# A change to a kernel

A Trainium2 kernel in raw Bass. Each change is traced through the code before it is run; then its result is given, and at the end why.

## The inputs

From the reference program:

~~~python
D_MODEL = 1024
BATCH = 1
SEQ = 128
DEPTH = 2
DEC_BATCH = 1
DEC_SEQ = 512
PAST_LEN = 128
GRID_W = 64
H_A = 4
D_A = 64
H_B = 4
D_B = 128
CONV_K = 5
CHUNK = 64
H_C = 4
D_C = 128
WIN_R = 8
WIN_C = 16
N_EXPERTS = 16
D_EXPERT = 1024
EC_FACTOR = 2
Q_BLOCK = 128
ROPE_BASE = 10000.0
EPS = 1e-6
NEG = -1e30
W_A = H_A * 2 * D_A
W_B = H_B * D_B
W_C = H_C * D_C
SPLIT_SIZES = (W_A, W_A, W_A,
               W_B, W_B, W_B, W_B,
               2 * H_B, 2 * H_B,
               W_C, W_C, W_C,
               D_MODEL, D_MODEL, D_MODEL)
D_IN = 3 * W_A + 4 * W_B + 4 * H_B + 3 * W_C + 3 * D_MODEL
kernel_name = 'hybrid_diffusion_prefix_trunk_step'
_drawn_inputs = setup_inputs
def setup_inputs(seed: int = 0) -> dict:
    key = jax.random.key(seed)
    keys = iter(jax.random.split(key, 40))
    def nrm(shape, scale):
        return jax.random.normal(next(keys), shape, jnp.float32) * scale
    D = D_MODEL
    dt = jnp.exp(jax.random.uniform(next(keys), (DEPTH, 2, H_B), jnp.float32, math.log(1e-3), math.log(1e-1)))
    return {
        'x_prompt': nrm((BATCH, SEQ, D), 1.0),
        'x_sample': nrm((DEC_BATCH, DEC_SEQ, D), 1.0),
        'c': nrm((DEC_BATCH, D), 1.0),
        'cache_diff_k': nrm((DEC_BATCH, DEPTH, PAST_LEN, H_A, 2 * D_A), 1.0),
        'cache_diff_v': nrm((DEC_BATCH, DEPTH, PAST_LEN, H_A, 2 * D_A), 1.0),
        'cache_na_k': nrm((DEC_BATCH, DEPTH, PAST_LEN, H_C, D_C), 1.0),
        'cache_na_v': nrm((DEC_BATCH, DEPTH, PAST_LEN, H_C, D_C), 1.0),
        'state_delta': nrm((DEC_BATCH, DEPTH, 2, H_B, D_B, D_B), 0.1),
        'c_ctx': nrm((D,), 1.0),
        'w_ada': nrm((DEPTH, D, 6 * D), 0.5 * D ** -0.5),
        'b_ada': nrm((DEPTH, 6 * D), 0.02),
        'g_norm1': 1.0 + nrm((DEPTH, D), 0.02),
        'g_norm2': 1.0 + nrm((DEPTH, D), 0.02),
        'w_in': nrm((DEPTH, D, D_IN), D ** -0.5),
        'conv_w': nrm((DEPTH, CONV_K, 3 * W_B), CONV_K ** -0.5),
        'a_log': jnp.log(jax.random.uniform(next(keys), (DEPTH, 2, H_B), jnp.float32, 1.0, 16.0)),
        'dt_bias': jnp.log(jnp.expm1(dt)),
        'g_onorm': 1.0 + nrm((DEPTH, D_B), 0.02),
        'lam_qk': nrm((DEPTH, 4, D_A), 0.1),
        'g_subln': 1.0 + nrm((DEPTH, 2 * D_A), 0.02),
        'rpb': nrm((DEPTH, H_C, 2 * WIN_R - 1, 2 * WIN_C - 1), 0.1),
        'w_br_a': nrm((DEPTH, W_A, D), W_A ** -0.5),
        'w_br_b': nrm((DEPTH, W_B, D), W_B ** -0.5),
        'w_br_c': nrm((DEPTH, W_C, D), W_C ** -0.5),
        'w_out': nrm((DEPTH, D, D), D ** -0.5),
        'w_router': nrm((DEPTH, D, N_EXPERTS), D ** -0.5),
        'w_e_gate': nrm((DEPTH, N_EXPERTS, D, D_EXPERT), D ** -0.5),
        'w_e_up': nrm((DEPTH, N_EXPERTS, D, D_EXPERT), D ** -0.5),
        'w_e_down': nrm((DEPTH, N_EXPERTS, D_EXPERT, D), D_EXPERT ** -0.5),
        'g_final': 1.0 + nrm((D,), 0.02),
    }
def setup_inputs(seed=0):
    import zlib
    import numpy as np
    out = dict(_drawn_inputs(seed))
    spreads = {}
    factors = {'cache_na_k': 3.719,
     'cache_na_v': 3.182,
     'state_delta': 3.342,
     'g_norm2': 6.615,
     'g_onorm': 8.0,
     'g_subln': 8.0,
     'rpb': 64.0,
     'g_final': 8.555}
    for name, (base, spread) in spreads.items():
        noise = np.random.default_rng([zlib.crc32(name.encode()), seed]).standard_normal(out[name].shape)
        drawn = base * np.exp(spread * noise) if base else spread * noise
        out[name] = __import__('jax').numpy.asarray(drawn.astype(out[name].dtype))
    for name, factor in factors.items():
        out[name] = (out[name] * factor).astype(out[name].dtype)
    return out
~~~

## The kernel

This version passes the check below. Parts that the changes do not touch are left out, as marked.

~~~python
import math
from contextlib import ExitStack
import numpy as np
import concourse.bass as bass
from concourse import mybir
F32 = mybir.dt.float32
U32 = mybir.dt.uint32
ALU = mybir.AluOpType
ACT = mybir.ActivationFunctionType
AX = mybir.AxisListType.X
P = 128
D = 1024
KD = D // P
# ... lines 14 to 37 left out
RING = 3
# ... lines 39 to 43 left out
UNITS_OF = dict(ada=0, fm=5, tm=5, br=5, late=0)
# ... lines 45 to 48 left out
for _s in [("va", 0), ("kc", 0), ("qc", 0), ("vc", 0), ("qa", 0), ("ka", 0)] + [("g" + b, i) for b in "ab" for i in (0, 1)]:
    if _a < 12:
        FILL += [("ada", _a), _s] + [("fold", _a)] * (_a % 4 == 3)
# ... lines 52 to 54 left out
SPILLED = [_f for _f in FILL if _f[0] not in ("ada", "fold")]
PLAN = [("ada", a) for a in range(4)] + [("qb", 0), ("kb", 0), ("vb", 0), ("zb", 0)]
PLAN += [_f for _f in FILL if _f[0] != "fold"] + LATE
PLAN += [("br" + b, i) for b in BRANCHES for i in (0, 1)] + [("wo", 0), ("wo", 1)]
def kind_of(name):
    return "ada" if name == "ada" else "late" if name == "gc" else "tm" if name in ("va", "vc") else "br" if name.startswith("br") else "fm"
CHUNK_AT, UNIT_AT = {}, {}
_u = 0
for _c, (_n, _i) in enumerate(PLAN):
    CHUNK_AT[_n, _i], UNIT_AT[_n, _i] = _c, _u
    _u += UNITS_OF[kind_of(_n)]
# ... lines 66 to 77 left out
MOE_DONE = {_m: _q + 1 + sum(_part == "d1" for _, _part in MOE[:_q + 1]) for _q, _m in enumerate(MOE)}
# ... lines 79 to 89 left out
def slot_of(c):
    l, q = c // LAYER_CHUNKS, c % LAYER_CHUNKS
    if q < PRE_CHUNKS:
        return q % RING, l * (PRE_CHUNKS // RING + NMOE // MRING) + q // RING + 1
    s, n = (q - PRE_CHUNKS) % MRING, (q - PRE_CHUNKS) // MRING + 1
    if s == RING:
        return s, l * (NMOE // MRING) + n
    return s, (l + 1) * (PRE_CHUNKS // RING) + l * (NMOE // MRING) + n
# ... lines 98 to 112 left out
def chunk_no(l, name, i=0):
    return l * LAYER_CHUNKS + CHUNK_AT[name, i]
def chunk_used(c):
    l, q = c // LAYER_CHUNKS, c % LAYER_CHUNKS
    if q < PRE_CHUNKS:
        name, i = PLAN[q]
        if name == "ada":
            return "ada_computed", ada_no(l, i) + 1
        if kind_of(name) == "late":
# ... lines 122 to 124 left out
        return "unit_computed", unit_no(l, name, i) + UNITS_OF[kind_of(name)]
# ... lines 126 to 133 left out
def constants():
# ... lines 135 to 145 left out
    for qt in (0, 1, NTS - 1):
# ... lines 147 to 149 left out
        masks.append(np.where((w >= cs) & (w < cs + WIN_C), 0.0, NEG))
# ... lines 151 to 156 left out
    ang = (pos[p // 32, :] * inv[p % quarter][:, None]).astype(np.float32)
    sign = np.where((p // quarter) % 2 == 0, -1.0, 1.0)[:, None]
    put("cos", np.cos(ang))
    put("sin", np.sin(ang) * sign)
    put("eps", np.full((P, 1), EPS))
# ... lines 162 to 181 stand in the diff
    unit = next(at)
    left = unit[3]
    for gap, n in GAPS.items():
        out[gap] = []
        for _ in range(n):
# ... lines 187 to 189 left out
            if left == 0:
                out[gap].append(unit[:3])
                unit = next(at, None)
# ... lines 193 to 201 left out
    out, at = {}, 0
# ... lines 203 to 242 left out
class Chain:
    def __init__(self, eng, sem):
        self.eng, self.sem, self.n = eng, sem, 0
    def mark(self, ins):
        ins.then_inc(self.sem, 1)
# ... lines 248 to 253 stand in the diff
def build(nc, A, O):
    with ExitStack() as ctx:
        sig = Signals(nc, ctx)
        def sb(name, words):
            return ctx.enter_context(nc.sbuf_tensor(name, [P, words], F32))
        xT = sb("xT", KD * T)[:, :].rearrange("p (k t) -> p k t", k=KD)
        hT = sb("hT", KD * T)[:, :].rearrange("p (k t) -> p k t", k=KD)
        ring = sb("ring", RING * 4096)[:, :].rearrange("p (s w) -> p s w", s=RING)
        ring = [ring[:, s, :] for s in range(RING)]
# ... lines 263 to 266 left out
        ccol = sb("ccol", 8 * KD + 6)
# ... lines 268 to 281 left out
        def at(off, shape):
            n = int(np.prod(shape))
            v = arena[:, off:off + n]
            if len(shape) == 2:
                v = v.rearrange("p (a b) -> p a b", a=shape[0])
            if len(shape) == 3:
                v = v.rearrange("p (a b c) -> p a b c", a=shape[0], b=shape[1])
            return v
# ... lines 290 to 305 left out
        lrow = [arena[:, 19968 + 1280 * i:21248 + 1280 * i] for i in range(2)]
        xl = arena[:, 22528:23808]
        GB, gL, gE = [[at(23808 + 1024 * a + 512 * i, (H, P)) for i in range(2)] for a in range(3)]
        XB, gN, gAT = GB[0:2], gL[0:2], gE[0:2]
        for a, bufs in enumerate((GB, gL, gE)):
            bufs += [at(19968 + 1024 * a + 512 * i, (H, P)) for i in range(2)]
# ... lines 312 to 317 stand in the diff
        ctok = [at(15360 + 1024 * i, (H, P)) for i in range(2)]
        cval = [at(15872 + 1024 * i, (H, P)) for i in range(2)]
        ckT = at(17408, (H, P))
        prob = [at(17920 + 1280 * i, (2, T)) for i in range(2)]
        comb = [at(20480 + 512 * i, (TS,)) for i in range(2)]
        combx = [at(21504 + 512 * i, (NTS, P)) for i in range(2)]
# ... lines 324 to 340 left out
        ring.append(at(15872, (4096,)))
# ... lines 342 to 358 left out
        W = [work[:, 512 * i:512 * i + 512] for i in range(6)]
# ... lines 360 to 410 left out
        def _(sp):
            def slot_free(c):
                if c == PRE_CHUNKS + RING or c == LAYER_CHUNKS + PRE_CHUNKS + RING:
                    sp.wait_ge(sig["rows_moved"], 16 * (MOVES * (c // LAYER_CHUNKS) + NT + 1))
                elif c >= RING:
                    name, value = chunk_used(slot_before(c))
                    sp.wait_ge(sig[name], value)
            def load(c, src, words=4096, n=512):
                slot_free(c)
                s = slot_of(c)[0]
                sp.dma_start(ring[s][:, 0:words].rearrange("p (k n) -> p k n", n=n), src)\
                    .then_inc(sig[f"chunk{s}_loaded"], 16)
            for l in range(DEPTH):
                def load_plan(q):
                    name, i = PLAN[q]
                    c = chunk_no(l, name, i)
                    if name == "ada":
# ... lines 428 to 430 left out
                    elif name == "wo":
                        load(c, A["w_out"][l].rearrange("(k p) n -> p k n", p=P)[:, :, 512 * i:512 * i + 512])
                    elif name.startswith("br"):
# ... lines 434 to 437 left out
                def store_plan(q):
# ... lines 439 to 442 left out
                    for j in range(5):
                        n = stage_no(name, i, j)
                        if n in ROTATED_AT:
                            continue
                        sp.wait_ge(sig["unit_emptied"], unit_no(l, name, i, j) + 1)
                        if kind_of(name) == "tm":
                            dst = to[:, 512 * j:512 * j + 512]
                        elif j:
# ... lines 451 to 494 left out
                sp.wait_ge(sig["mod_ready"], 6 * (l + 1))
# ... lines 496 to 525 left out
                for g in range(2, 6):
# ... lines 527 to 530 left out
                    back(flat(gsig[g]), "g" + BRANCHES[g // 2], g % 2, f"gate{g % 2}_loaded")
# ... lines 532 to 544 left out
        def _(pool):
# ... lines 546 to 548 left out
            for l in range(DEPTH):
# ... lines 550 to 572 left out
                def load_sums(m):
                    d, t = PAIRS[m]
                    pool.dma_start(GB[m % NBUF].rearrange("p h c -> p (h c)"),
                                   gscr[l, H * P * (NT * d + t):H * P * (NT * d + t + 1)].partition_broadcast(P))\
                        .then_inc(sig[f"sums{m % NBUF}_loaded"], 16)
# ... lines 578 to 612 left out
                for p in range(NG // 2):
                    for r, (name, j) in enumerate(ROTATED):
                        if ROTATED_IN[r] != p:
                            continue
# ... lines 617 to 626 left out
                for i, (kk, vv) in enumerate((("cache_diff_k", "cache_diff_v"), ("cache_na_k", "cache_na_v"))):
                    if i:
                        pool.wait_ge(sig["state_stored"], 32 * (l + 1))
                    pool.dma_start(ctok[i], A[kk][0, l]).then_inc(sig[f"cache{i}_loaded"], 16)
                    pool.dma_start(cval[i], A[vv][0, l]).then_inc(sig[f"cache{i}_loaded"], 16)
                pool.wait_ge(sig["scratch_moved"], 48 * (l + 1))
                def load_bias(h):
# ... lines 634 to 638 left out
                    for r in range(GROWS):
                        off = ((l * H + h) * (2 * WIN_R - 1) + WIN_R - 1 - r) * row + COLS - 1
                        pool.dma_start(bmt[h % 2][COLS * r:COLS * r + COLS, 0, :].rearrange("p (r x) -> p r x", r=GROWS),
                                       bass.AP(scr.tensor, off, [[RPW - 1, COLS], [row, GROWS], [1, WINK]]))\
                            .then_inc(sig[f"bias{h % 2}_loaded"], 16)
                def mask_bias(h):
                    b = bmt[h % 2]
                    raw = b[:, 0, :].rearrange("p (b a x) -> p a b x", b=NTS, a=2)
                    pool.wait_ge(sig[f"bias{h % 2}_loaded"], 16 * GROWS * (l * H // 2 + h // 2 + 1))
# ... lines 648 to 651 left out
                    for kind in range(3):
                        for half in range(2):
# ... lines 654 to 656 left out
                            if kind == 2 * half:
                                for s in range(2):
                                    x = slice(COLS // 2 * (1 - s), COLS // 2 * (2 - s))
                                    pool.tensor_tensor(out[:, 64 * s:64 * s + 64].rearrange("p (a b c) -> p a b c", a=2, b=NTS),
                                                       rel[:, :, :, x], mask[:, x].unsqueeze(1).unsqueeze(1)
                                                       .to_broadcast([P, 2, NTS, COLS // 2]),
                                                       ALU.add).then_inc(sig["bias_ready"], 1)
                            else:
                                pool.tensor_tensor(out.rearrange("p (a b c) -> p a b c", a=2, b=NTS), rel,
                                                   mask.unsqueeze(1).unsqueeze(1).to_broadcast([P, 2, NTS, COLS]), ALU.add)\
# ... lines 667 to 678 left out
                for half in range(2):
# ... lines 680 to 683 left out
                    pool.tensor_tensor(x, x, xtmpp[:, half], ALU.add).then_inc(sig["prompt_added"], 1)
# ... lines 685 to 687 left out
                for e in range(NE + 1):
                    if e < NE:
                        if e >= NROWS:
                            pool.wait_ge(sig["rows_turned"], l * NE + e - NROWS + 1)
                        pool.indirect_dma_start(picked[e % NROWS][0:SL, :], None, h2rows[l],
                                                bass.IndirectOffsetOnAxis(token[:, e:e + 1], 0))\
                            .then_inc(sig[f"rows{e % NROWS}_loaded"], 16)
# ... lines 695 to 697 left out
                    if e >= 2:
# ... lines 699 to 705 left out
                        pool.indirect_dma_start(moesum[l], bass.IndirectOffsetOnAxis(token[:, s:s + 1], 0),
                                                Y[s % NROWS][0:SL, :], None, compute_op=ALU.add)\
# ... lines 708 to 712 left out
        def _(pe):
# ... lines 714 to 720 left out
            def chunk_in(c):
                s, n = slot_of(c)
                pe.wait_ge(sig[f"chunk{s}_loaded"], 16 * n)
                return ring[s].rearrange("p (k n) -> p k n", n=512)
            def used(ins):
                ins.then_inc(sig["unit_computed"], 1)
            def project(l, name, i, src, kk=KD, wait=None, after=None):
                c = chunk_no(l, name, i)
                w = chunk_in(c)
                bank = begin(unit_no(l, name, i))
                for m in range(4):
                    for k in range(kk):
                        if wait and m == 0:
                            pe.wait_ge(*wait(k))
# ... lines 735 to 739 left out
                for m in range(4):
                    bank = begin(unit_no(l, name, i, 1 + m))
                    for k in range(kk):
                        if wait and m == 0:
                            pe.wait_ge(*wait(KD + k))
# ... lines 745 to 749 left out
            def ada(l, a):
                w = chunk_in(chunk_no(l, "ada", a))
                j, big = a % 4, W[1 if l and a < 4 else 5]
                if a >= 4 and j == 0:
                    pe.wait_ge(sig["mod_ready"], 6 * l + a // 2)
                for r in range(2):
                    for q in range(4):
                        at0 = 8 * (2 * q + r) + 6 - 2 * j
                        last = mm(big[32 * q:32 * q + 8, :], ccol[:, at0:at0 + 8], w[:, 2 * q + r, :],
                                  start=j == 0 and r == 0, stop=j == 3 and r == 1)
# ... lines 760 to 765 stand in the diff
                    last = mm(W[5][:, 8 * m:8 * m + 8], adarow[a >= 4][:, tile_t(m)], C("fold")[:, 0:8], start=True, stop=True)
                last.then_inc(sig["ada_computed"], 1)
                yield
            def modulate(l, a):
                for _ in ada(l, a):
                    pass
            def fill_rows(l, name, i):
                w = chunk_in(chunk_no(l, name, i))
                bank = begin(unit_no(l, name, i))
                for m in range(4):
                    for k in range(KD):
                        last = mm(bank[:, tile_t(m)], w[:, k, m * P:(m + 1) * P], hT[:, k, TS:T],
                                  start=k == 0, stop=k == KD - 1)
                        if m == 3 and k == KD - 1:
                            used(last)
                        if k % 4 == 3:
                            yield
                for m in range(4):
                    bank = begin(unit_no(l, name, i, 1 + m))
                    for k in range(KD):
                        last = mm(bank[:, :], w[:, k, m * P:(m + 1) * P], hT[:, k, 0:TS],
                                  start=k == 0, stop=k == KD - 1)
                        if k == KD - 1:
                            used(last)
                        yield
            def fill_tokens(l, name, i):
                w = chunk_in(chunk_no(l, name, i))
                for t in range(NT):
                    big = begin(unit_no(l, name, i, t))
                    for k in range(KD):
                        last = mm(big[:, :], hT[:, k, tile_t(t)], w[:, k, :], start=k == 0, stop=k == KD - 1)
                        if k == KD - 1:
                            used(last)
                        yield
            def late_units(l, i):
                for j in range(5):
                    n = 5 * (2 * l + i) + j
                    w = chunk_in(chunk_no(l, *LATE[i]))
                    if n:
                        pe.wait_ge(sig["late_emptied"], n)
                    for s in range(KD):
# ... lines 807 to 814 left out
                        if s == KD - 1:
                            last.then_inc(sig["late_computed"], 1)
                        yield
            def rows_of_16(banks, at0, k, start, stop):
                q = k % 4
                w = small[:, at0 + 16 * k:at0 + 16 * k + 32]
# ... lines 821 to 835 stand in the diff
                mm(W[1][:, 0:TP], ones[:, :], sqsum[:, TS:T], start=True, stop=False)
                pe.wait_ge(sig["squared"], KD * (n + 1))
                mm(W[0][:, :], ones[:, :], sqb[:, 1, 0:TS], start=False, stop=True)
                mm(W[1][:, 0:TP], ones[:, :], sqb[:, 1, TS:T], start=False, stop=True)\
                    .then_inc(sig["square_summed"], 1)
# ... lines 841 to 852 left out
            for l in range(DEPTH):
                if l == 0:
                    modulate(0, 3)
                    for _ in fold(0, 3):
# ... lines 857 to 885 left out
                for i, s in enumerate(("qb", "kb", "vb", "zb")):
# ... lines 887 to 891 left out
                    project(l, s, 0, hT, wait=(lambda k: (sig["h_ready"], 2 * l * KD + k + 1)) if i == 0 else None,
                            after=beside_gate if s == "zb" else None)
                fills = filler(l)
                def fill(gap):
                    for _ in range(GAPS[gap]):
                        next(fills, None)
# ... lines 898 to 971 left out
                for _ in fills:
                    pass
                for br in range(2):
# ... lines 975 to 979 left out
                    pe.wait_ge(sig[f"cache{br}_loaded"], 32 * (l + 1))
# ... lines 981 to 990 left out
                    def scores(i):
# ... lines 992 to 1001 left out
                        elif br:
                            q = aQ[:, h, tile_t(qt)]
                            mm(s[0][:, 2 * P:3 * P], q, ckT[:, h, :], start=True, stop=True)
                            for u in range(2):
                                for at_, k in columns(aK[:, h, 0:TS], (qt + u - 1) % NTS):
                                    last = mm(s[0][:, P * u + at_.start:P * u + at_.stop], q, k, start=True, stop=True)
# ... lines 1008 to 1057 left out
                    for i in range(NA):
                        if i == 0:
                            for _ in range(KD):
                                next(extra)
# ... lines 1062 to 1065 left out
                        if i and AUNITS[i][1] in (1, 2):
                            if AUNITS[i][1] == 1:
                                pe.wait_ge(sig["attn_out"], NPV * nb + AUNITS[i][0] + 1)
                            for _ in range(KD // 2):
                                next(extra)
# ... lines 1071 to 1087 left out
                for u in range(KD):
                    half, m = u // 4, u % 4
                    if m == 0:
                        wo.append(chunk_in(chunk_no(l, "wo", half)))
# ... lines 1092 to 1180 left out
                def turn_rows(e):
                    b = e % NROWS
                    pe.wait_ge(sig[f"rows{b}_loaded"], 16 * (l * len(range(b, NE, NROWS)) + e // NROWS + 1))
# ... lines 1184 to 1187 left out
                def expert_chunk(e, part):
                    n = moe_no(l, e, part)
                    w = chunk_in(l * LAYER_CHUNKS + PRE_CHUNKS + MOE_AT[e, part])\
# ... lines 1191 to 1193 left out
                    if half == 0 and l * NE + e:
                        if kind == "g":
                            pe.wait_ge(sig["hid_gated"], l * NE + e)
                        elif kind == "u":
# ... lines 1198 to 1288 left out
        def _(act):
# ... lines 1290 to 1292 left out
            for half in range(2):
                act.dma_start(xT[:, 4 * half:4 * half + 4, :], A["x"][:, 4 * half:4 * half + 4, :])\
                    .then_inc(sig[f"x{half}_loaded"], 16)
# ... lines 1296 to 1298 left out
            def emptied(ins):
                ins.then_inc(sig["unit_emptied"], 1)
# ... lines 1301 to 1304 left out
            def ada(l, a):
                act.wait_ge(sig["ada_computed"], ada_no(l, a) + 1)
                if a % 4 == 3:
                    a_(adarow[a >= 4], W[1 if l and a < 4 else 5][:, :], ACT.Copy).then_inc(sig["mod_ready"], 1)
            def fold(l, a):
                act.wait_ge(sig["ada_computed"], ada_no(l, a) + 2)
                a_(mod[:, 4 * a - 12:4 * a + 4, :].rearrange("p (j m) g -> p j m g", m=4),
                   W[5][:, 0:32].rearrange("p (m j g) -> p j m g", m=4, j=4), ACT.Copy).then_inc(sig["mod_ready"], 1)
# ... lines 1313 to 1340 left out
            for k in range(KD):
                if k % 4 == 0:
                    act.wait_ge(sig[f"x{k // 4}_loaded"], 16)
# ... lines 1344 to 1347 left out
            for l in range(DEPTH):
# ... lines 1349 to 1390 left out
                def keep_keys(t):
# ... lines 1392 to 1395 left out
                    ch.wait()
# ... lines 1397 to 1430 left out
                def square_out(i):
                    t = GROUPS[i][1]
                    act.wait_ge(sig["o_added"], NG * l + i + 1)
                    for h in range(H):
                        n = H * (NT * l + [g[1] for g, add in zip(GROUPS, ADDS) if add].index(t)) + h
# ... lines 1436 to 1465 left out
                for br in range(2):
# ... lines 1467 to 1475 left out
                    def exps(i):
# ... lines 1477 to 1489 left out
                        elif br == 0:
# ... lines 1491 to 1510 left out
                    def copy_out(h):
# ... lines 1512 to 1515 left out
                        elif br:
# ... lines 1517 to 1549 left out
                for b, s in enumerate(BRANCHES):
                    for half in range(2):
# ... lines 1552 to 1555 left out
                        act.wait_ge(sig[f"gate{half}_loaded"], 16 * (3 * l + b + 1))
# ... lines 1557 to 1576 left out
                def route(i, tiles, cols, bank, sums):
# ... lines 1578 to 1580 left out
                    a_(rstd[:, tiles], sums[:, 0:tiles.stop - tiles.start], ACT.Sqrt, bias=eps, scale=1.0 / D)\
# ... lines 1582 to 1658 left out
        def _(dve):
            v_ = nc.vector
            ch = Chain(dve, sig["vec_chain"])
            TT, TSC, STT = v_.tensor_tensor, v_.tensor_scalar, v_.scalar_tensor_tensor
# ... lines 1663 to 1670 left out
            def add_square(n, k, words=T):
                if 1 <= k < KD - 1:
# ... lines 1673 to 1676 left out
                    TT(total, total if k > 1 else sqb[:, 0, 0:words], sqb[:, k % 2, 0:words], ALU.add)\
                        .then_inc(sig["square_added"], 1)
            def norm_scale(g, col):
                cols = GRP[g][1]
                for k in range(KD):
                    STT(hT[:, k, cols], xT[:, k, cols], col(k, g), rt[:, 0, cols], ALU.mult, ALU.mult)\
# ... lines 1683 to 1690 left out
            v_.memset(ccol[:, :], 0.0).then_inc(sig["cond_cleared"], 1)
            dve.wait_ge(sig["consts_loaded"], 16)
            for l in range(DEPTH):
# ... lines 1694 to 1701 left out
                dve.wait_ge(sig["mod_ready"], 6 * l + 2)
                ch.link(TT(mod[:, 0:16, :], mod[:, 0:16, :],
                           vcol[:, 0:16].unsqueeze(2).to_broadcast([P, 16, 2]), ALU.add))
                ch.link(STT(amod[:, 0], mod[:, 8:16, :], 1.0, vcol[:, V_G1:V_G1 + 8].unsqueeze(2).to_broadcast([P, KD, 2]),
                            ALU.add, ALU.mult))
# ... lines 1707 to 1712 left out
                for a, b in ((0, 2), (TS + 2, TS + 6), (T + 6, T + 8)):
                    ch.mark(v_.memset(pre[:, :, a:b], 0.0))
                for s in range(2):
                    ins = v_.memset(state[2 + s], 0.0)
                    if s:
                        ins.then_inc(sig["state_zeroed"], 1)
                ch.wait()
                for i, s in enumerate(("qb", "kb", "vb")):
                    for h in range(H):
# ... lines 1722 to 1728 left out
                        for j in range(1, CONV):
                            last = STT(dst, src[:, j:j + T + 4], taps[j], dst, ALU.mult, ALU.add)
# ... lines 1731 to 1737 left out
                ch.mark(v_.tensor_copy(by_tile(beta), ab[:, :, 8:16].rearrange("p t (d h) -> p t d h", d=2)))
                ch.link(TT(by_tile(gt1), ab[:, :, 0:8].rearrange("p t (d h) -> p t d h", d=2),
                           dtb.unsqueeze(1).to_broadcast([P, NT, 8]).rearrange("p t (d h) -> p t d h", d=2), ALU.add))
                STT(gt2, gt1, -1.0, gt1, ALU.mult, ALU.max).then_inc(sig["dt_abs"], 1)
                dve.wait_ge(sig["rates_ready"], 2 * l + 2)
                ch.mark(TSC(beta, beta, 1.0, None, ALU.add))
                ch.link(STT(gt1, gt1, 0.0, gt2, ALU.max, ALU.add))
                for d in range(2):
                    g, x = [y[:, 20 * d:20 * d + 20].rearrange("p (t h) -> p t h", t=NT) for y in (gg, gt1)]
                    last = STT(g, x, -1.0, nega[:, 4 * d:4 * d + 4].unsqueeze(1).to_broadcast([P, NT, H]), ALU.mult, ALU.mult)
                last.then_inc(sig["g_ready"], 1)
                ch.mark(v_.reciprocal(beta, beta))
# ... lines 1750 to 1760 left out
                ch.mark(TSC(ssq, ssq, EPS, P * EPS, ALU.add, ALU.mult))
                ch.link(TSC(ssk, ssk, EPS, None, ALU.add))
# ... lines 1763 to 1765 left out
                def differences(m):
                    d, t = PAIRS[m]
                    n, p = 2 * NT * l + m, m % NBUF
                    dve.wait_ge(sig[f"sums{p}_loaded"], 16 * (pairs_on(p) * l + m // NBUF + 1))
# ... lines 1770 to 1772 left out
                    STT(gL[p], heads(C("tri")[:, (1 - d) * P:(2 - d) * P]), FAR, gE[p], ALU.mult, ALU.add)\
                        .then_inc(sig["gdiff_ready"], 1)
                    STT(gE[p], heads(C("strict")[:, d * P:(d + 1) * P]), -FAR, gE[p], ALU.mult, ALU.add)\
                        .then_inc(sig["gdiff_ready"], 1)
                def lower(m):
# ... lines 1778 to 1781 left out
                    ch.mark(TT(gL[p], gL[p], h4(W[2 * (t % 2)]), ALU.mult))
                    TT(gE[p], gE[p], h4(W[2 * (t % 2) + 1]), ALU.mult).then_inc(sig["lower_ready"], 1)
                    ch.wait()
# ... lines 1785 to 1802 left out
                for j in range(NB - 1, 0, -1):
                    row = lrow[j % 2][:, 0:NM * j].rearrange("p (m c) -> p m c", c=j)
                    prod = xl[:, 0:NM * j].rearrange("p (m c) -> p m c", c=j)
                    ch.mark(TT(prod, row, Xc[:, :, j:j + 1].to_broadcast([P, NM, j]), ALU.mult))
                    if j > 1:
                        ch.mark(spread_row(j - 1))
                    ch.wait()
# ... lines 1810 to 1821 left out
                ch.mark(TT(bk1.rearrange("p (d c) -> p d c", d=2), beta.rearrange("p (d c) -> p d c", d=2), both(rk), ALU.mult))
                ch.link(TT(bexp, bk2, eg, ALU.mult))
                dve.wait_ge(sig["vtok_ready"], NT * (l + 1))
                def rotate(hook):
                    for (name, j), part in ROTATIONS[hook]:
# ... lines 1827 to 1830 left out
                            if n:
                                dve.wait_ge(sig["rotated"], n)
                            ch.link(v_.stream_shuffle(rot, x, [(i + 16) % 32 for i in range(32)]))
                        elif part == 1:
                            ch.mark(TT(rot, rot, C("sin"), ALU.mult))
                        elif part == 2:
# ... lines 1837 to 1847 stand in the diff
                        TT(gVB[a], gVB[a], gKB[a], ALU.subtract).then_inc(sig["v_ready"], 1)
                    for a, (d, t, st) in enumerate(two):
                        dve.wait_ge(sig["s_computed"], 6 * n + a + 3)
# ... lines 1851 to 1856 stand in the diff
                        last = v_.tensor_copy(gV[a], h4(W[a]))
# ... lines 1858 to 1863 stand in the diff
                        for a in range(2):
                            r = block_rows(a, s)
# ... lines 1866 to 1871 stand in the diff
                        spread_inverse(2 * p + 3)
                    rotate((p, 5))
                    dve.wait_ge(sig["av_computed"], 2 * n + 1)
                    for a, (d, t, st) in enumerate(two):
                        for h in range(H):
                            last = STT(st[:, h, :], st[:, h, :], of(egl, d, t)[:, h:h + 1], W[a][:, tile_t(h)], ALU.mult, ALU.add)
                        last.then_inc(sig["state_updated"], 1)
                    dve.wait_ge(sig["av_computed"], 2 * n + 2)
                    ch.wait()
                    for a, (d, t, st) in enumerate(two):
                        ch.link(TT(gO[a], gO[a], h4(W[2 + a]), ALU.add))
                        ot = otok[:, t, :].rearrange("p (h c) -> p h c", h=H)
                        if ADDS[2 * p + a]:
                            dve.wait_ge(sig["o_added"], 2 * n + a)
                            TT(ot, ot, gO[a], ALU.add).then_inc(sig["o_added"], 1)
# ... lines 1887 to 1891 left out
                STT(orms, orms, 1.0 / P, ssq, ALU.mult, ALU.add).then_inc(sig["token_sums"], 1)
# ... lines 1893 to 1898 left out
                for h in range(H):
# ... lines 1900 to 1902 left out
                    STT(obT[:, h, 0:TS], W[b][:, :], gcol, obT[:, h, 0:TS], ALU.mult, ALU.mult)
                    STT(obT[:, h, TS:T], W[b + 1][:, 0:TP], gcol, obT[:, h, TS:T], ALU.mult, ALU.mult)\
# ... lines 1905 to 1907 left out
                v_.tensor_reduce(lam4[:, 0:2], lq.rearrange("p (a b c) -> p a b c", a=2, b=2)[:, :, 0, :], AX, ALU.add)\
                    .then_inc(sig["lam_dots"], 1)
                for br in range(2):
                    nb = 2 * l + br
                    if br:
                        dve.wait_ge(sig["mod_ready"], 6 * (l + 1))
                        ch.link(TT(mod[:, 16:48, :], mod[:, 16:48, :],
                                   vcol[:, 16:48].unsqueeze(2).to_broadcast([P, 32, 2]), ALU.add))
                        STT(amod[:, 1], mod[:, 32:40, :], 1.0, vcol[:, V_G2:V_G2 + 8].unsqueeze(2).to_broadcast([P, KD, 2]),
                            ALU.add, ALU.mult).then_inc(sig["mod2_ready"], 1)
                    if br == 0:
                        dve.wait_ge(sig["lam_exp"], l + 1)
                        ch.link(TT(lamc, lam4[:, 3:4], lam4[:, 2:3], ALU.subtract))
                        ch.link(TSC(lamc, lamc, -lam0, None, ALU.add))
                    def maxima(i):
# ... lines 1923 to 1926 left out
                        if h < 0:
                            m = mxp.rearrange("p (g c) -> p g c", c=2)
                            if br == 0:
                                ch.mark(v_.tensor_reduce(m[:, :, 1], h4(s[2]), AX, ALU.max))
# ... lines 1931 to 1934 left out
                        elif br == 0:
# ... lines 1936 to 1938 left out
                        else:
# ... lines 1940 to 1943 left out
                            ch.mark(STT(near[:, 0:2 * P], s[0][:, 0:2 * P], P ** -0.5, bmt[h % 2][:, TAIL[qt], :],
                                        ALU.mult, ALU.add))
# ... lines 1946 to 1948 left out
                    def combine(i):
# ... lines 1950 to 1956 left out
                        if h < 0:
# ... lines 1958 to 1962 left out
                            if br == 0:
                                ch.link(TSC(cfg[:, :, 1], cfg[:, :, 1], lamc, None, ALU.mult))
                                ch.mark(TT(cm, pc[1], cols4(cfg[:, :, 1]), ALU.mult))
                                ch.link(TT(pc[0], pc[0], cols4(cfg[:, :, 0]), ALU.mult))
                                TT(cm, pc[0], cm, ALU.add).then_inc(sig["probs_ready"], 1)
# ... lines 1968 to 1971 left out
                        if br == 0:
                            ch.link(v_.reciprocal(cf[p], rs[p][:, 0:2]))
                            ch.link(TSC(prob[p][:, 1, :], prob[p][:, 1, :], cf[p][:, 1:2], lamc, ALU.mult, ALU.mult))
                            ch.mark(STT(x, prob[p][:, 0, CTX[0]], cf[p][:, 0:1], prob[p][:, 1, CTX[1]], ALU.mult, ALU.add))
                            STT(comb[p], prob[p][:, 0, MAIN[0]], cf[p][:, 0:1], prob[p][:, 1, MAIN[1]], ALU.mult, ALU.add)\
                                .then_inc(sig["probs_ready"], 1)
                        else:
                            ch.link(v_.reciprocal(cf[p][:, 0:1], rs[p][:, 0:1]))
                            ch.mark(TSC(x, prob[p][:, 0, 2 * P:3 * P], cf[p][:, 0:1], None, ALU.mult))
# ... lines 1981 to 1988 left out
                    ch.wait()
                def scale_sub(h):
# ... lines 1991 to 1994 left out
                    STT(oaT[:, h, :], oaT[:, h, :], vcol[:, V_GS:V_GS + 1], rt1[:, h, :], ALU.mult, ALU.mult)\
                        .then_inc(sig["sub_scaled"], 1)
                dve.wait_ge(sig["late_stored"], 160 * (l + 1))
                for b in range(3):
                    for half in range(2):
                        def merge(dst, gate, prod):
                            if b == 0:
                                TT(dst, gate, prod, ALU.mult).then_inc(sig["merged_ready"], 1)
                            else:
                                ch.link(TT(prod, gate, prod, ALU.mult))
                                TT(dst, dst, prod, ALU.add).then_inc(sig["merged_ready"], 1)
# ... lines 2006 to 2015 left out
                ch.mark(v_.memset(wr2[:, 2 * KD * NE:], 0.0))
                for g in range(2):
                    ch.mark(TT(wsh[:, :, g, :], wrt, mod[:, 24:32, g].unsqueeze(2).to_broadcast([P, KD, NE]), ALU.mult))
                ch.wait()
                v_.tensor_reduce(wsum, wsh.rearrange("p k g e -> p g e k"), AX, ALU.add)
# ... lines 2021 to 2024 left out
                ch.mark(v_.memset(best[0:NE, SL:SL + 16], 0.0))
                ch.link(v_.memset(slot[0:NE, SL:SL + 16], 0.0))
                dve.wait_ge(sig["x_moved"], 16 * (2 * l + 2))
                for u in range(KD):
                    dve.wait_ge(sig["unit_emptied"], wo_unit(l, u // 4, u % 4) + 1)
                    x = xT[:, u, 0:TS]
                    TT(x, x, xtmp[:, u % 2, :], ALU.add).then_inc(sig["x_added"], 1)
                    add_square(2 * l + 1, u, TS)
                def route(i, tiles):
# ... lines 2034 to 2043 left out
                    ch.link(TT(lg, lg, added, ALU.add))
                    ch.link(v_.tensor_reduce(sof[:, tiles], lg, AX, ALU.max))
                    TT(lg, lg, spread(sof), ALU.subtract).then_inc(sig["logits_shifted"], 1)
                def shares(i, tiles):
# ... lines 2048 to 2050 left out
                    ch.link(v_.tensor_reduce(sof[:, tiles], aff[:, tiles, :], AX, ALU.add))
# ... lines 2052 to 2074 left out
                TSC(slot[0:NE, SLS:SL], rank[:, SLS:SL], float(TS), None, ALU.add).then_inc(sig["slots_ready"], 1)
# ... lines 2076 to 2089 left out
                def modulate_rows(e):
# ... lines 2091 to 2093 left out
                    for b in range(2):
                        turned = W[b][:, 0:4 * (SLS + SLOTP)].rearrange("p (k s) -> p k s", k=4)
                        for g, cols in groups:
                            scale = amod[:, 1, 4 * b:4 * b + 4, g].unsqueeze(2).to_broadcast([P, 4, cols.stop - cols.start])
                            ch.mark(TT(x[:, 4 * b:4 * b + 4, cols], turned[:, :, cols], scale, ALU.mult))
                    ch.wait()
                    for g, cols in groups:
                        add = mod[:, 24:32, g].unsqueeze(2).to_broadcast([P, KD, cols.stop - cols.start])
                        last = TT(x[:, :, cols], x[:, :, cols], add, ALU.add)
                    last.then_inc(sig["xe_ready"], 1)
                def copy_rows(e):
# ... lines 2105 to 2110 left out
                    for c in range(4):
                        r = slice(SLOTP * c, SLOTP * c + SLOTP)
                        STT(y[SLS:SLS + SLOTP, 256 * c:256 * c + 256], W[5][r, 0:256], gpro[r, e:e + 1], gatep[r, :],
                            ALU.mult, ALU.mult)
                    dve.wait_ge(sig["moe_computed"], moe_no(l, e, "d1") + 1)
                    for half in range(2):
                        r = slice(SLS * half, SLS * half + SLS)
                        STT(y[0:SLS, 512 * half:512 * half + 512], W[2][r, :], gsam[r, e:e + 1], gates[r, :],
# ... lines 2119 to 2142 left out
            def finish(t):
                dve.wait_ge(sig["tokens_rooted"], 2 * DEPTH + t + 1)
                ch.link(v_.reciprocal(orms[:, t:t + 1], orms[:, t:t + 1]))
                STT(ysum[t], ysum[t], orms[:, t:t + 1], frow, ALU.mult, ALU.mult).then_inc(sig["y_ready"], 1)
            dve.wait_ge(sig["vectors_loaded"], 16 * DEPTH + 16)
            dve.wait_ge(sig["scattered"], 16 * SUMS * DEPTH)
            for t in range(NT):
                for half, bank in enumerate(last_banks(t)):
                    dve.wait_ge(sig["sum_turned"], (KD + 2) * (DEPTH - 1) + 2 * t + half + 1)
                    x = ysum[t][:, 512 * half:512 * half + 512]
                    last = TT(x, bank[:, :], x, ALU.add)
# ... lines 2154 to 2179 left out
def kernel(**inputs):
    import concourse.bacc as bacc
    from concourse.bass_utils import run_bass_kernel_spmd
# ... lines 2183 to 2192 left out
    return tuple(r.results[0][f"out_{name}"] for name, _ in _OUTS)
~~~

## The check

Each version is built for the chip and then run in the instruction-level simulator with its race detector on. The run must end, and the outputs must be finite and agree with the reference within bounds. A version can fail by a data race, a semaphore race, a deadlock, NaN or inf, wrong values, a read of memory that it has not written, or a refusal by the build. The simulator fills memory that was never written with NaN and refuses most reads of bytes that still belong to an earlier tile. The race detector takes semaphore waits and drains, with what follows from them, as order. Queue order serves between TensorE's matmuls and transposes, except in the row-tile case below; on another engine it does not order a compute instruction's write after an earlier compute instruction's read, whatever the distance. It also counts as data races, when nothing orders them, two engines on one PSUM bank and 32-partition quadrant, reads included; two matmuls from different row tiles of one tiling mode into one bank and quadrant; and two Pool instructions in which different Q7 cores both read or both write the same 16 partitions, the cores being counted from each operand's start partition. A wait on an engine's compute instruction covers its earlier compute instructions. Most reads of SBUF or PSUM bytes last written under another tensor's name are refused, padding included.

## Change 1, to the kernel above

~~~diff
--- before.py
+++ after.py
@@ -162,20 +162,30 @@
     c[:, CSTW + D:] = np.arange(T)
     put("fold", (np.arange(P)[:, None] % 32 == np.arange(NE)[None, :]) * 1.0)
     return c
+SUMMED = 8
+SUM_AT = {(0, 1): [(0, 4)], (0, 2): [(0, 9)], (0, 3): [(0, 3)], (0, 5): [(1, 4)],
+          (1, 0): [(1, 4)], (1, 1): [(1, 4)], (1, 2): [(1, 4)], (1, 3): [(2, 4)], (1, 4): [(2, 4)], (1, 5): [(2, 4)],
+          (2, 0): [(2, 4)], (2, 3): [(3, 4)], (2, 4): [(3, 4)], (2, 5): [(3, 4)], (3, 0): [(3, 4)]}
 NSTAGE = 8
 STEPS = (9, 8, 8, 8, 8, 8)
 GAPS = {("kv", 3): 3, ("kv", 4): 3} | {("pp", _t): 11 for _t in range(5)} | {"inverse": 90}
 GAPS |= {(_i, _j): _q for _i in range(5) for _j, _q in enumerate(STEPS)}
 GAPS |= {("o", _h): 8 if _h == 4 else 3 for _h in (4, 0, 1, 2, 3)}
 def fill_units():
-    units = []
+    units, summed = [], None
     for name, i in FILL:
-        if name == "ada":
+        if name == "ada" and i >= SUMMED:
+            summed = i
+        elif name == "ada":
             units.append((name, i, 0, 2))
         elif name == "fold":
             units.append((name, i, 0, 1))
         else:
-            units += [(name, i, j, 8) for j in range(5)]
+            units += [(name, i, j, 8) for j in range(2)]
+            if summed:
+                units.append(("ada", summed, 0, 1))
+                summed = None
+            units += [(name, i, j, 8) for j in range(2, 5)]
     return units
 def drains():
     at, left, out = iter(fill_units()), 0, {}
@@ -248,6 +258,8 @@
         self.n += 1
     def wait(self):
         self.eng.wait_ge(self.sem, self.n)
+    def wait_last_but_one(self):
+        self.eng.wait_ge(self.sem, self.n - 1)
     def link(self, ins):
         self.mark(ins)
         self.wait()
@@ -312,6 +324,7 @@
         gcT = at(25344 + 1024, (P,))[0:2 * NT * H, :]
         gVB, gV, gZT, gO = [[at(o, (H, P)) for o in (19968 + 1024 * i, 20480 + 1024 * i if i < 3 else 17408)] for i in range(4)]
         gKB, gKD = gV, gVB
+        held, unitcol = at(17920, (512,)), at(18432, (15,))
         aV = at(12800, (NT, BR))
         Q = [at(5120, (H, T)), at(7680, (H, T))]
         K = [at(10240, (H, T)), xflat[:, H * T:2 * H * T].rearrange("p (h t) -> p h t", h=H)]
@@ -760,6 +773,16 @@
                     if r == 1:
                         last.then_inc(sig["ada_computed"], 1)
                     yield
+            def ada_summed(l, a):
+                w = chunk_in(chunk_no(l, "ada", a))
+                j = a % 4
+                if j == 0:
+                    pe.wait_ge(sig["mod_ready"], 6 * l + a // 2)
+                pe.wait_ge(sig["block_summed"], 2 * ((12 - SUMMED) * l + a - SUMMED + 1))
+                for g in range(2):
+                    q, r = 2 * (j % 2) + g, 2 * j + g
+                    last = mm(W[5][32 * q:32 * q + 8, :], unitcol[:, 7 - r:15 - r], w[:, g, :], start=j < 2, stop=j >= 2)
+                last.then_inc(sig["ada_computed"], 1)
             def fold(l, a):
                 pe.wait_ge(sig["mod_ready"], 6 * l + a // 4 * 2 + 1)
                 for m in range(4):
@@ -821,15 +844,23 @@
                 mm(banks[0][32 * q:32 * q + 32, :], w, hT[:, k, 0:TS], start=start, stop=stop)
                 return mm(banks[1][32 * q:32 * q + 32, 0:TP], w, hT[:, k, TS:T], start=start, stop=stop)
             def filler(l):
+                summed = None
                 for name, i in FILL:
-                    if name == "ada":
+                    if name == "ada" and i >= SUMMED:
+                        summed = i
+                    elif name == "ada":
                         yield from ada(l, i)
                     elif name == "fold":
                         yield from fold(l, i)
-                    elif kind_of(name) == "tm":
-                        yield from fill_tokens(l, name, i)
                     else:
-                        yield from fill_rows(l, name, i)
+                        pieces = (fill_tokens if kind_of(name) == "tm" else fill_rows)(l, name, i)
+                        for _ in range(2 * KD):
+                            yield next(pieces)
+                        if summed:
+                            ada_summed(l, summed)
+                            summed = None
+                            yield
+                        yield from pieces
             def norm_sum(n):
                 pe.wait_ge(sig["square_added"], SQADDS * (n + 1))
                 mm(W[0][:, :], ones[:, :], sqsum[:, 0:TS], start=True, stop=False)
@@ -1837,11 +1868,44 @@
                             ch.link(TT(x, x, C("cos"), ALU.mult))
                         else:
                             TT(x, x, rot, ALU.add).then_inc(sig["rotated"], 1)
+                def sum_block(a):
+                    s, n = slot_of(chunk_no(l, "ada", a))
+                    w = ring[s].rearrange("p (k n) -> p k n", n=512)
+                    dve.wait_ge(sig[f"chunk{s}_loaded"], 16 * n)
+                    for k in range(KD):
+                        c = [ccol[:, 8 * k + 6 + g:8 * k + 7 + g] for g in range(2)]
+                        if k == 0:
+                            ch.mark(v_.tensor_scalar(held, w[:, 0, :], c[1], None, ALU.mult))
+                            yield
+                            ch.mark(v_.tensor_scalar(w[:, 0, :], w[:, 0, :], c[0], None, ALU.mult))
+                            yield
+                            continue
+                        for g in range(2):
+                            if (k, g) in ((1, 0), (KD - 1, 1)):
+                                ch.wait()
+                            else:
+                                ch.wait_last_but_one()
+                            ins = STT(w[:, g, :], w[:, k, :], c[g], held if k == 1 and g else w[:, g, :], ALU.mult, ALU.add)
+                            if k == KD - 1:
+                                ins.then_inc(sig["block_summed"], 1)
+                            else:
+                                ch.mark(ins)
+                            yield
+                v_.memset(unitcol, 0.0).then_inc(sig["column_set"], 1)
+                dve.wait_ge(sig["column_set"], 2 * l + 1)
+                v_.memset(unitcol[:, 7:8], 1.0).then_inc(sig["column_set"], 1)
+                sums = [sum_block(a) for a in range(SUMMED, 12)]
+                def sum_some(p, at_):
+                    for a, count in SUM_AT.get((p, at_), ()):
+                        ch.wait()
+                        for _ in range(count):
+                            next(sums[a], None)
                 for p in range(NG // 2):
                     n = NG // 2 * l + p
                     two = [(d, t, state[d + (2 if t == NTS else 0)]) for d, t in GROUPS[2 * p:2 * p + 2]]
                     for a, (d, t, st) in enumerate(two):
                         ch.mark(TT(gVB[a], vtok[:, t, :].rearrange("p (h c) -> p h c", h=H), cols4(of(bk1, d, t)), ALU.mult))
+                    sum_some(p, 0)
                     for a, (d, t, st) in enumerate(two):
                         dve.wait_ge(sig["s_computed"], 6 * n + a + 1)
                         ch.link(TT(gKB[a], h4(W[a]), cols4(of(bexp, d, t)), ALU.mult))
@@ -1851,6 +1915,7 @@
                         last = TT(gO[a], h4(W[2 + a]), cols4(of(eg, d, t)), ALU.mult)
                     last.then_inc(sig["v_ready"], 1)
                     rotate((p, 1))
+                    sum_some(p, 1)
                     dve.wait_ge(sig["v_computed"], 5 * n + 2)
                     dve.wait_ge(sig["v_ready"], 7 * n + 3)
                     for a in range(2):
@@ -1858,6 +1923,7 @@
                     last.then_inc(sig["v_ready"], 1)
                     for a, (d, t, st) in enumerate(two):
                         ch.mark(TT(gKD[a], ktok[:, t, :].rearrange("p (h c) -> p h c", h=H), cols4(of(kds, d, t)), ALU.mult))
+                    sum_some(p, 2)
                     dve.wait_ge(sig["v_ready"], 7 * n + 4)
                     for s in range(1, 4):
                         dve.wait_ge(sig["v_computed"], 5 * n + s + 2)
@@ -1866,6 +1932,7 @@
                             last = TT(gV[a][r], gV[a][r], h4(W[3 + (s == 2)])[r], ALU.subtract)
                         last.then_inc(sig["v_ready"], 1)
                         rotate((p, 1 + s))
+                        sum_some(p, 2 + s)
                     if 2 * p + 2 < NG:
                         dve.wait_ge(sig["s_computed"], 6 * n + 6)
                         spread_inverse(2 * p + 2)
~~~

### Trace

1. The diff in order.
 - `SUMMED`, `SUM_AT`: which DVE stage does how many steps of the sums for ada 8 to 11.
 - `fill_units`: ada 8 to 11 become one step, placed after two units of the following projection.
 - `Chain.wait_last_but_one`: waits for `n - 1`.
 - `held` at arena 17920..18432, `unitcol` at 18432..18447.
 - PE `ada_summed`: ring slot, `unitcol`, W[5], `block_summed`, `ada_computed`.
 - `filler`: the same placement as in `fill_units`.
 - DVE `sum_block`, `column_set`, `sums`, `sum_some`, and calls at stages (p,0) to (p,5).

2. Arithmetic. The old code multiplied block k by the window `ccol[:, 8k+6-2j : 8k+14-2j]`, so column 8k+6+g lands in output row 2j+g. The new code forms sum over k of `w[:, k, :]` times `ccol[:, 8k+6+g]`, leaving g=0 in `w[:, 0, :]` and g=1 in `w[:, 1, :]`. `unitcol` has a one at column 7; the slice 7-r:15-r puts it at row r = 2j+g. For r=7 the slice is 0:8 and for r=0 it is 7:15, both inside 15. The rows agree.

3. PSUM. q = 2*(j%2)+g gives quadrants 0,1 for j=0, 2,3 for j=1, then 0,1 and 2,3 again. `start=j < 2` opens each quadrant once. The Trainium skill's PSUM page says a first matmul clears bits in the bank only over the quadrants it writes, so j=1 leaves quadrants 0 and 1 alone. At j=2 rows 4 and 5 get their value, and the zero columns add nothing to the others. The fold matrix `p % 32 == col` sums the quadrants: eight rows, each present once. The wait `mod_ready >= 6l+4` at a=8 keeps the Act reads of W[5] from fold 7 ahead.

4. Step counts. `sum_block` yields 2 at k=0 and 14 for k=1..7, 16 in all. Block 0 gets 4+9+3=16; blocks 1, 2 and 3 get 4 times 4. Each adds 2 to `block_summed`, at (7,0) and (7,1), so the PE wait for 2, 4, 6, 8 in layer 0 and 10 onward in layer 1 matches.

5. Does the DVE chain order every read after a write? (1,0) does `ch.wait()`, so w0 is complete. At (1,1) `held` is complete, since n-1 covers everything before (1,0). At (2,0) n-1 covers (1,0), the writer of w0; at (2,1) it covers (1,1), the writer of w1. (7,0) waits through (6,0). It marks nothing, so (7,1) needs the full wait to reach (6,1), and it has it. A batch that begins elsewhere calls `ch.wait()` first, which is stronger.

6. Writes after reads on the DVE. k=0: the first multiply reads w0, the second reads and writes w0, with no wait between. (1,0) reads w1 and (1,1) reads and writes w1, again without one that covers the read. The rule stated for the detector makes this suspicious. The printed passing lines in `differences` include `STT(gL[p], ..., gE[p], ...)` directly followed by `STT(gE[p], ..., gE[p], ...)`: an earlier read, then an in-place update that itself reads the same bytes, with no wait. The new pairs have exactly that form, with identical access ranges in both instructions, so the detector demonstrably accepts the form. It stays the riskiest ordering point. A pure overwrite, `held` at the start of the next block, falls after a batch's `ch.wait()`, which covers (1,1) of the previous block.

7. Slot ownership. The DVE waits `chunk{s}_loaded >= 16 * n` before touching the slot. PE reads w0 and w1 after `block_summed`. SP refills after `chunk_used`, `ada_computed` at ada_no+1, which `ada_summed` still raises once. So the DMA write is behind both DVE and PE.

8. `unitcol`: memset, wait for 2l+1, then column 7 set to one. PE does not wait on `column_set`, but `block_summed` comes from later DVE instructions and a wait covers earlier ones. `ccol` is filled before ada 0 on PE, and the DVE has already waited `mod_ready`.

9. Deadlock, PE side. Filler positions, taking the order from the printed loop with ada 4 first: qc ends at 126, ada 7 at 128, vc at 168, fold at 169, ada 8 at 186, qa at 210, ada 9 at 227, ka at 251, ada 10 at 268, ada 11 at 309, the end at 414. Gaps before the p loop give 6+55+90=151; each p gives 49. Ada 8 falls in gap (0,4), ada 9 in (1,3), ada 10 in (2,2), ada 11 in (3,1). The sums end at (0,3), (1,2), (2,0), (3,0), each at an earlier stage. The exact place of the gaps in the PE loop is left out.

10. Deadlock, loads. Ada 8 is plan index 16 and follows qc in its slot (126, before the loop). Ada 9 follows vc (168, gap (0,1)), wanted at (0,5). Ada 10 follows qa (210, gap (1,1)), wanted at (1,3). Ada 11 follows ka (251, gap (2,0)), wanted at (2,3). Chunk ka needs ada 8 released at 186 and starts at 211; ga0 needs ada 9 released at 227 and starts at 252. No circle appears. SP stores between these loads are partly left out.

11. `filler` against `fill_units`: 16 steps are two units in both `fill_rows` (8 half-row steps, then 8) and `fill_tokens`; then one, then 24. The Act drains follow the same list, and ada 11 still precedes fold 11.

12. Memory. `gO[1]` ends at 17920, `lrow` and `gVB` begin at 19968; `held` and `unitcol` lie between. `prob[0]` begins at 17920, but its attention writes come after Act has passed fold 11, hence after `ada_computed`, PE's reads and the DVE's. The fourth ring slot, 15872..19968, serves the MoE chunks only. Other names in the left-out arena lines cannot be checked.

13. Operands: fp32 SBUF throughout, [P,1] scalars, all at partition 0, legal for the DVE; M=8 at 32q is legal for PE.

14. Weighing: no printed line yields a certain fault. The riskiest new access is the in-place write of w0 and w1 after the sibling's read, closed by the same form in `differences`; next come the hidden arena neighbours. A pass is expected.

Verdict before the run: it passes the check (chance of passing: 77 in 100).

### Result

The version passed the check.

## Why change 1 passed

A near version failed with a data race:

~~~text
RaceCondition: Single-core race (core 0)
READ(ring) without proper synchronization with prior op WRITE(ring) which is DVE instruction #341, but this READ is only synchronized with DVE instructions through #340.
Prior Instruction I-17495 : DVE TensorScalarPtr out=[dt.float32@ring_set+4096:[[12288, 128], [1, 512]]] in=[dt.float32@ring_set+4096:[[12288, 128], [1, 512]], dt.float32@ccol_set+6:[[70, 128], [1, 1]]] op0=AluOpType.mult reverse0=False op1=AluOpType.bypass reverse1=False apply_transpose=False is_tensor_scalar_addr=False is_scalar_tensor_tensor=False is_tensor_tensor_scan=False negate_second_output=False  update:S[vec_chain]++1
[cut]
~~~

From that version to this one:

~~~diff
--- before.py
+++ after.py
@@ -1882,5 +1882,8 @@
                             continue
                         for g in range(2):
-                            ch.wait_last_but_one()
+                            if (k, g) in ((1, 0), (KD - 1, 1)):
+                                ch.wait()
+                            else:
+                                ch.wait_last_but_one()
                             ins = STT(w[:, g, :], w[:, k, :], c[g], held if k == 1 and g else w[:, g, :], ALU.mult, ALU.add)
                             if k == KD - 1:
~~~

The easiest place to break is the DVE read-after-write chain in `sum_block`. `wait_last_but_one` waits for `self.n - 1`, which suffices only while the newest marked instruction is not the producer of the bytes read next.

At (k, g) = (1, 0) the newest mark is the in-place multiply of `w[:, 0, :]`, and that block is the accumulator read next. At (7, 1) the preceding (7, 0) raises `block_summed` and marks nothing, so `self.n` is still (6, 1), the writer of `w[:, 1, :]`. The line `if (k, g) in ((1, 0), (KD - 1, 1)): ch.wait()` covers both places. Elsewhere n-1 reaches at least the writer needed: at (2, 0) it covers (1, 0), and at (1, 1) it is the in-place multiply of `w[:, 0, :]`, one mark after the writer of `held`.

The near version used `ch.wait_last_but_one()` everywhere. Its message names DVE instruction #341, a TensorScalarPtr multiplying `ring_set+4096` in place with `ccol_set+6`, and a later READ synchronised only through #340. Offset 4096 is slot 1, where ada 8 (plan index 16) sits, and `ccol` column 6 is k=0, g=0. The reader is cut off and is likely the (1, 0) STT.

The deciding rule comes from the message and the stated check: queue order on the DVE does not order the read. The Trainium skill's VectorE page agrees that the DRAIN after each DVE op does not make a same-engine read-after-write safe, and names a semaphore as one cure. A separate failure at (7, 1) was not run.

On a chip. No chip run of this version is shown, and a pass in the simulator leaves that open.

The trace in hindsight. The forecast was right. Step 5 decided it: it derives the full waits at (1, 0) and (7, 1) and shows n-1 enough elsewhere, which the near message bears out for the first. Recounted: 16 steps per block; `block_summed` 2 to 8, then 10 onward; ada positions 186, 227, 268, 309 of 414; 151 steps before the p loop and 49 per pass.

The result settles, for the simulator, step 6's doubt about an in-place write after an unwaited read of the same range, and the deadlock question in steps 9 and 10. Steps 9, 10 and 12 rested partly on left-out lines: gap placement, SP stores and arena neighbours. Step 12 also leaves unchecked the layer 1 writes of `held` and `unitcol` over layer 0's uses; the run showed no fault there.

To carry over. When a full same-engine wait is relaxed to "last but one", list for each instruction which mark wrote its inputs. Check especially the first step of the interleaving and any step whose predecessor increments a different semaphore, since there the newest mark may be the producer.
